# A change to a kernel

A Trainium2 kernel in raw Bass. Each change is traced through the code before it is run; then its result is given, and at the end why.

## The inputs

From the reference program:

~~~python
D_MODEL = 1024
BATCH = 1
SEQ = 512
DEPTH = 2
DEC_BATCH = 8
DEC_SEQ = 16
PAST_LEN = 1024
CHUNK = 64
A_HEADS = 16
A_HEAD_DIM = 64
A_WIDTH = A_HEADS * A_HEAD_DIM
A_DECAY_RANK = 64
A_ICLR_RANK = 64
A_GATE_RANK = 128
A_COLS = 3 * A_WIDTH + A_DECAY_RANK + A_ICLR_RANK + A_GATE_RANK
A_GN_EPS = 64e-5
B_HEADS = 4
B_KEY_DIM = 256
B_VAL_DIM = 512
B_QK_WIDTH = B_HEADS * B_KEY_DIM
B_V_WIDTH = B_HEADS * B_VAL_DIM
B_COLS = 2 * B_QK_WIDTH + 2 * B_V_WIDTH
GATE_COLS = 2 * D_MODEL
IN_COLS = A_COLS + B_COLS + GATE_COLS
FFN_HIDDEN = 4 * D_MODEL
ROPE_BASE = 10000.0
NORM_EPS = 1e-6
kernel_name = 'hybrid_rwkv7_retention_streaming_encoder_step'
_drawn_inputs = setup_inputs
def setup_inputs(seed: int = 0) -> dict:
    key = jax.random.key(seed)
    ks = jax.random.split(key, 32)
    f32 = jnp.float32
    def nrm(i, shape, scale):
        return jax.random.normal(ks[i], shape, f32) * scale
    return {
        'x_prompt': nrm(0, (BATCH, SEQ, D_MODEL), 1.0),
        'x_sample': nrm(1, (DEC_BATCH, DEC_SEQ, D_MODEL), 1.0),
        'state_shift': nrm(2, (DEPTH, DEC_BATCH, A_COLS), 1.0),
        'state_rwkv': nrm(3, (DEPTH, DEC_BATCH, A_HEADS, A_HEAD_DIM, A_HEAD_DIM), 0.3),
        'state_ret': nrm(4, (DEPTH, DEC_BATCH, B_HEADS, B_KEY_DIM, B_VAL_DIM), 0.3),
        'c_prompt': nrm(5, (BATCH, D_MODEL), 1.0),
        'c_sample': nrm(6, (DEC_BATCH, D_MODEL), 1.0),
        'ada_w': nrm(7, (DEPTH, D_MODEL, 6 * D_MODEL), 0.5 * D_MODEL ** -0.5),
        'ada_b': nrm(8, (DEPTH, 6 * D_MODEL), 0.02),
        'norm_pre': 1.0 + nrm(9, (DEPTH, 2, D_MODEL), 0.02),
        'norm_post': 1.0 + nrm(10, (DEPTH, 2, D_MODEL), 0.02),
        'w_in': nrm(11, (DEPTH, D_MODEL, IN_COLS), D_MODEL ** -0.5),
        'a_mu': jax.random.uniform(ks[12], (DEPTH, A_COLS), f32, 0.0, 1.0),
        'a_w0': jax.random.uniform(ks[13], (DEPTH, A_WIDTH), f32, -6.0, -1.0),
        'a_w2': nrm(14, (DEPTH, A_DECAY_RANK, A_WIDTH), 0.1),
        'a_a0': nrm(15, (DEPTH, A_WIDTH), 0.1),
        'a_a2': nrm(16, (DEPTH, A_ICLR_RANK, A_WIDTH), 0.5 * A_ICLR_RANK ** -0.5),
        'a_g2': nrm(17, (DEPTH, A_GATE_RANK, A_WIDTH), A_GATE_RANK ** -0.5),
        'a_kk': 0.85 + nrm(18, (DEPTH, A_WIDTH), 0.05),
        'a_ka': 1.0 + nrm(19, (DEPTH, A_WIDTH), 0.05),
        'a_rk': nrm(20, (DEPTH, A_HEADS, A_HEAD_DIM), 0.1),
        'a_ln_w': 1.0 + nrm(21, (DEPTH, A_WIDTH), 0.02),
        'a_ln_b': nrm(22, (DEPTH, A_WIDTH), 0.02),
        'w_branch_a': nrm(23, (DEPTH, A_WIDTH, D_MODEL), A_WIDTH ** -0.5),
        'w_branch_b': nrm(24, (DEPTH, B_V_WIDTH, D_MODEL), B_V_WIDTH ** -0.5),
        'w_out': nrm(25, (DEPTH, D_MODEL, D_MODEL), D_MODEL ** -0.5),
        'w_ffn_up': nrm(26, (DEPTH, D_MODEL, FFN_HIDDEN), D_MODEL ** -0.5),
        'w_ffn_down': nrm(27, (DEPTH, FFN_HIDDEN, D_MODEL), FFN_HIDDEN ** -0.5),
    }
def setup_inputs(seed=0):
    import zlib
    import numpy as np
    out = dict(_drawn_inputs(seed))
    spreads = {}
    factors = {'norm_post': 4.794, 'a_ln_w': 8.0, 'a_ln_b': 8.0}
    for name, (base, spread) in spreads.items():
        noise = np.random.default_rng([zlib.crc32(name.encode()), seed]).standard_normal(out[name].shape)
        drawn = base * np.exp(spread * noise) if base else spread * noise
        out[name] = __import__('jax').numpy.asarray(drawn.astype(out[name].dtype))
    for name, factor in factors.items():
        out[name] = (out[name] * factor).astype(out[name].dtype)
    return out
~~~

## The kernel

This version passes the check below. Parts that the changes do not touch are left out, as marked.

~~~python
import numpy as np
import concourse.bass as bass
from concourse import mybir
from contextlib import ExitStack
F32 = mybir.dt.float32
F32R = mybir.dt.float32r
ACT = mybir.ActivationFunctionType
ALU = mybir.AluOpType
D = 1024
DEPTH = 2
SEQ, DEC_B, DEC_T, PAST = 512, 8, 16, 1024
TOK = SEQ + DEC_B * DEC_T
HALF = TOK // 2
NBLK = TOK // 128
PB = SEQ // 128
KD = D // 128
# ... lines 17 to 19 left out
RH, RK, RV = 4, 256, 512
FFN = 4 * D
LEVELS = 7
S_LEVELS = 4
# ... lines 24 to 29 left out
C_LC = 896
C_HM = C_LC + 64 * LEVELS
# ... lines 32 to 44 left out
def shape_constants():
# ... lines 46 to 55 left out
    for lv in range(LEVELS - 1):
        m = 1 << lv
        low = (row // (2 * m) == col // (2 * m)) & (row // m % 2 == 1) & (col // m % 2 == 0)
        high = (row // (2 * m) == col // (2 * m)) & (row // m % 2 == 0) & (col // m % 2 == 1)
        at = C_LC if lv == 0 else C_LC + 64 + 64 * lv
        c[:, at:at + 64] = low | (row == col)
        if lv == 0:
            c[:, C_LC + 64:C_LC + 128] = high | (row == col)
# ... lines 64 to 98 left out
POINTS = {"in": 2, "v": 1, "s": 1, "y": 1, "x": 1, "t": 1, "z": 1, "lt": 0, "la": 2, "lb": 2, "lb6": 1, "uw": 1, "ca": 1, "cb": 1, "cb3": 3, "pre": 1, "pre1": 2, "pre2": 2, "post": 2, "end": 99}
# ... lines 100 to 106 left out
def jobs_of_layer():
    jobs = [("lora", 2, 8, "a"), ("rkv0", 3, 8, "a")]
    jobs += [(n, OWN_TILES[n] + 3 * (n[1].isdigit() and int(n[1]) < PAIRS - 1), 8, "a") for n in FILLS]
    jobs.append(("ba", 8, 8, "v"))
    for h in range(RH):
        jobs.append((f"bb{h}", 8, 4, "v"))
    jobs.append(("out", 8, 8, "v"))
    for f in range(8):
        jobs.append((f"up{f}", 4, 8, "a"))
        jobs.append((f"down{f}", 8, 4, "v"))
    return jobs
def number_jobs():
    start, freed_by, kt = {}, [], []
    for l in range(DEPTH):
        for name, n, k, by in jobs_of_layer():
            start[l, name] = len(freed_by)
            freed_by += [by] * n
            kt += [k] * n
    return start, freed_by, kt
def rw_groups(lv):
    return (0, 1, 2) if lv < S_LEVELS else (0, 1)
def group_blocks(g):
    return range(4 * g, min(4 * g + 4, 2 * NBLK))
TURNS = (("v", 4), ("v", 0), ("v", 1), ("v", 2), ("v", 3), ("k", 4, 0), ("k", 1, 2), ("k", 3))
STEPS = [(b, k) for b in (0, 1, 4, 5) for k in range(2)]
# ... lines 132 to 138 stand in the diff
    "ve_tr": [n for b in range(NBLK) for n in [f"s{2 * b}", f"s{2 * b + 1}"] + [f"e{b // 2}"] * (b % 2 or b == PB)],
    "ve_in": ["x0.0", "x0.1", "x0.2"] + [f"T{n}" for n in LEVEL_GROUPS],
    "ve_gn": ["yc", "var", "gr", "gm", "ya"],
    "ve_pr": ["sk", "kr", "rk", "kb", "bo", "ea", "ab"],
    "ve_ch": ["u0", "ss1", "u1", "ss2", "u2", "u4", "ss3", "um", "u3", "ss4", "snew"],
    "ac_tr": [f"t{b}" for b in range(NBLK)],
    "ac_in": ["z"] + [f"X{n}" for n in LEVEL_GROUPS] + ["uw"],
    "ac_gn": ["sq", "sd"],
    "ac_pr": ["sig0", "sig1", "sq", "nr", "ea", "exp"],
    "ac_ch": ["sT", "su", "y", "spo", "sout"],
    "pe_rt": [f"a{i}" for i in range(8)] + ["st0", "s0", "s1", "st1", "s2", "s3", "st2", "s4", "y0", "st3", "y1", "st4", "y2", "x0", "y3",
                                           "st5", "x1", "st6", "x2", "st7", "ys", "x3", "rs", "sp0", "sp1", "xs"],
    "ve_rt": ["ks", "st0", "p0", "p1", "st1", "p2", "p3", "st2", "p4", "st3", "r0", "r1", "st4", "r2", "m0", "r3", "st5", "m1", "lo0",
              "st6", "m2", "lo1", "st7", "m3", "lo2", "r4", "lo3", "m4", "lo4"],
    "ac_rt": [f"a{i}" for i in range(8)] + ["sd0", "sd1", "e0", "sd2", "e1", "sd3", "e2", "e3", "hi0", "hi1", "hi2", "sq4", "sd4", "e4", "sp0",
                                            "hi3", "sp1", "hi4"],
    "ve_ro": ["rope"],
}
ADA_N = 256
ADA_LAYER = 6 * D // ADA_N
ADA_FIRST = 2 * D // ADA_N
ADA_OUT = (0, 0, 2, 2, 2, 2, 2, 2)
ADA_POST, ADA_PRE = 4, 1
ADA_UP, ADA_DOWN = (0, 2, 2, 2, 2, 2, 2, 2), (0, 2, 2, 1, 1, 1, 1, 1)
ADA_AHEAD = ADA_FIRST + sum(ADA_OUT)
# ... lines 164 to 189 left out
def build(nc, io, outs, scratch):
    START, FREED_BY, KT = number_jobs()
    TILES = len(FREED_BY)
    PEV, VEV, ACV = marks_pe(), marks_ve(), marks_ac()
    def freed(g, by):
        return FREED_BY[:g].count(by)
    with ExitStack() as ctx:
# ... lines 197 to 203 left out
        c1 = sb("c1", NC1)
# ... lines 205 to 213 left out
        ps = ctx.enter_context(nc.psum_tensor("ps", [128, 8, 512], F32))
# ... lines 215 to 220 left out
        ident, bones, ones = c1[:, C_ID:C_ID + 128], c1[:, C_BD:C_BD + 128], c1[:, C_ONE:C_ONE + 128]
# ... lines 222 to 230 left out
        X, at = cut(0, KD * TOK, TOK)
# ... lines 232 to 247 left out
        def first_tile(n):
            at_ = KD * ADA_N * (n % 6)
            if n % 6 < 2:
                return acc[:, at_:at_ + KD * ADA_N]
# ... lines 252 to 270 left out
        SC = sc.rearrange("p (m w n) -> p m w n", w=4, n=128)
        LTI, BRT, AKT, KRT = (SC[:, :, w] for w in range(4))
        XX = AKT
# ... lines 274 to 277 left out
        XTF, at = cut(at, 2 * NBLK * 128, 128)
# ... lines 279 to 282 left out
        T1 = U.rearrange("p t (q n) -> p (t q) n", n=64)
# ... lines 284 to 319 left out
        ve_order, ac_order = sem("ve_order"), sem("ac_order")
        w_in = [sem("w_in0"), sem("w_in1")]
        hi_done, lo_done, mm_done = sem("hi_done"), sem("lo_done"), sem("mm_done")
        psum_read_a, psum_read_v = sem("psum_read_a"), sem("psum_read_v")
        tmp_used, relu_done, sq_done, up_sq = sem("tmp_used"), sem("relu_done"), sem("sq_done"), sem("up_sq")
        const_in, par_in, ada_in, x_in, ret_in, rw_in, lw_in, m_in, x_back = (
            sem("const_in"), sem("par_in"), [sem("ada_in0"), sem("ada_in1")], sem("x_in"), sem("ret_in"), sem("rw_in"),
            sem("lw_in"), [sem(f"m_in{t}") for t in range(KD)], sem("x_back"))
        sr_in = [sem(f"sr_in{i}") for i in range(3)]
        sr_out = [sem(f"sr_out{i}") for i in range(3)]
        ada_first, ct_zero = [sem(f"ada_first{n}") for n in range(ADA_FIRST)], sem("ct_zero")
        ada_used, ada_row, ada_turned = sem("ada_used"), sem("ada_row"), sem("ada_turned")
        z_out, qk_in, vg_in, sg_in = [sem("z_out0"), sem("z_out1")], sem("qk_in"), sem("vg_in"), sem("sg_in")
        x_out, m_out, rw_out, sh_out, y_out, kp_out = (
            sem("x_out"), sem("m_out"), sem("rw_out"), sem("sh_out"), sem("y_out"), sem("kp_out"))
        zero_done = sem("zero_done")
        def halves(a):
            return a.rearrange("p (h n) -> p h n", h=2)
        def five_blocks(b):
            return ps[:, b:b + 2, :].rearrange("p a n -> p (a n)")[:, 0:TOK]
        def token_sums(b):
            return ps[:, b, 448:448 + 2 * NBLK].rearrange("p (b q) -> p b q", q=2)
        def output_bank(j):
            return ps[:, 2 + 3 * (j % 2):5 + 3 * (j % 2), :].rearrange("p a (h n) -> p (a h) n", n=256)[:, 0:NBLK]
        token_rows = ps[:, 7, 384:384 + 2 * NBLK].rearrange("p (t q) -> p t q", q=2)
        def half(q):
# ... lines 346 to 351 stand in the diff
        up_v = io["w_ffn_up"].rearrange("l (k p) (c n) -> l c p k n", p=128, n=128)
        down_v = io["w_ffn_down"].rearrange("l (f k p) (c n) -> l f c p k n", p=128, k=4, n=128)
        ba_v = io["w_branch_a"].rearrange("l (k p) (c n) -> l c p k n", p=128, n=128)
        bb_v = io["w_branch_b"].rearrange("l (f k p) (c n) -> l f c p k n", p=128, k=4, n=128)
        out_v = io["w_out"].rearrange("l (k p) (c n) -> l c p k n", p=128, n=128)
        ada_v = io["ada_w"].rearrange("l (k p) (c n) -> l c p k n", p=128, n=ADA_N)
        def weight_of(l, name, i):
            if name == "lora":
                return w_in_v[l, 24 + i]
            if name == "rkv0":
                return w_in_v[l, 8 * i]
            if name == "ba":
                return ba_v[l, (i + KD - 2) % KD]
            if name == "out":
                return out_v[l, i]
            if name in FILLS:
                _, kind, i = filler(l, name)[i]
                if kind == "rkv":
                    return w_in_v[l, int(name[1]) + 1 + 8 * i]
                if i >= GATE0:
                    return w_in_v[l, 74 + i - GATE0]
                if i >= Z_ALL:
                    return w_in_v[l, 82 + i - Z_ALL]
                h, i = divmod(i, 12)
                base = 26 + 2 * h + i if i < 2 else 34 + 2 * h + i - 2 if i < 4 else 42 + 4 * h + i - 4 if i < 8 else 58 + 4 * h + i - 8
# ... lines 377 to 396 left out
        def part_of(l, name, emit, each=1):
            tiles_, units = units_in(name)
            at_ = [0]
            def point(where):
                count = POINTS[where if where in POINTS else where.rstrip("0123456789")] * each
                for _ in range(min(count, tiles_ * units - at_[0])):
                    emit(at_[0] // units, at_[0] % units)
                    at_[0] += 1
# ... lines 405 to 410 left out
        def wait_mark(eng, which, *key):
            s_, v_ = {"pe": (pe_mark, PEV), "ve": (ve_mark, VEV), "ac": (ac_mark, ACV)}[which]
            eng.wait_ge(s_, v_[key])
# ... lines 414 to 416 left out
        def _(sp):
# ... lines 418 to 439 left out
            sp.dma_start(c1[:], io["const1"]).then_inc(const_in, 16)
# ... lines 441 to 454 left out
        def _(po):
# ... lines 456 to 461 left out
            for l in range(DEPTH):
# ... lines 463 to 469 left out
                for r0, nm, col in rows:
                    src = io[nm][l]
                    src = src.rearrange("a b -> (a b)") if len(src.shape) == 2 else src
                    n = src.shape[0] // 128
                    po.dma_start(PR[r0:r0 + n, col:col + 128], src.rearrange("(t n) -> t n", n=128)).then_inc(par_in, 16)
# ... lines 475 to 485 left out
                po.dma_start(scratch["x"], X).then_inc(x_out, 16)
                wait_mark(po, "ve", l, "h0.3")
                po.wait_ge(x_out, 16 * (l + 1))
                po.memset(XTF, 0.0).then_inc(zero_done, 1)
                for p in range(PAIRS):
                    n = PAIRS * l + p
                    po.wait_ge(rw_out, 96 * n)
                    for e in range(2):
                        for q in range(2):
                            po.dma_start(SN[half(e), :, half(q)], io["state_rwkv"][l, e:DEC_B:2, 2 * p + q].rearrange("b v k -> v b k")).then_inc(rw_in, 16)
                    wait_stage(po, "ac_ch", n, "sout")
                    for q in range(2):
                        for e in range(2):
                            po.dma_start(outs[6][l, e:DEC_B:2, 2 * p + q].rearrange("b v k -> v b k"), SN[half(e), :, half(q)]).then_inc(rw_out, 16)
                        po.dma_start(outs[3][l, 0, 2 * p + q], SPO[0:64, half(q)]).then_inc(rw_out, 16)
# ... lines 501 to 503 left out
                def queries_and_keys(h):
                    po.dma_start(QK, scratch["z"][12 * h:12 * h + 4].rearrange("t p n -> p t n")).then_inc(qk_in, 16)
                    for a, src, n in HEAD_CONSTS:
                        po.dma_start(C2[:, 2 * TOK + a:2 * TOK + a + n], io["const2"][:, src + n * h:src + n * (h + 1)]).then_inc(ret_in, 16)
# ... lines 508 to 564 left out
                po.dma_start(X, scratch["x"]).then_inc(x_back, 16)
# ... lines 566 to 579 left out
            for j in range(4):
                wait_mark(po, "ac", DEPTH - 1, f"o.{j}")
                cols = slice(256 * j, 256 * j + 256)
# ... lines 583 to 587 left out
        def _(pe):
# ... lines 589 to 593 left out
            def mm(out, lhsT, rhs, start=True, stop=True):
                return pe.matmul(out, lhsT, rhs, start=start, stop=stop, skip_group_check=True)
            def tr(out, in_):
                n = in_.shape[0]
                return pe.transpose(out, in_, c1[0:n, C_ID:C_ID + n])
# ... lines 599 to 606 left out
            def ada_turn():
                m = to_turn.pop()
                pe.wait_ge(ada_row, m + 1)
                for j in range(2):
                    t = 2 * (m % ADA_LAYER) + j
                    last = mm(ps[:, turned_bank(m), NSTREAM * t:NSTREAM * t + NSTREAM], ROW[:, m % 2, 128 * j:128 * j + 128], c1[:, C_SEL:C_SEL + NSTREAM])
# ... lines 613 to 630 left out
            def gemm(l, name, parts=(), beside=None):
# ... lines 632 to 657 left out
                def tile(g, i, s):
# ... lines 659 to 663 left out
                    elif behind:
# ... lines 665 to 676 left out
            def channel_sums(mat, src, n, bank):
                for hf in range(2):
                    for i in range(n):
                        last = mm(ps[:, bank + hf, 0:HALF], mat, src[:, i, HALF * hf:HALF * hf + HALF], i == 0, i == n - 1)
# ... lines 681 to 686 left out
            def head_sums(src):
                for b in range(NBLK):
                    last = mm(token_rows[:, b], src[:, block_of(b)], c1[:, C_HM:C_HM + 2])
# ... lines 690 to 711 left out
            def prepare(l, p):
                n, ch = PAIRS * l + p, block_of(p)
                lora2 = lambda bank, q, hf: mm(ps[:, bank, 0:HALF], lw[half(q), ch], ZL[half(q), 0, HALF * hf:HALF * hf + HALF])
                if p:
                    wait_stage(pe, "ac_in", n - 1, "z")
# ... lines 717 to 735 left out
            def group_norm(l, p):
                n = PAIRS * l + p
                yield
                if p < PAIRS - 1:
                    wait_stage(pe, "ac_in", n + 1, "z")
# ... lines 741 to 757 left out
            def flat(bank, c, n):
                return ps[:, bank + c // 512, c % 512:c % 512 + n]
# ... lines 760 to 767 left out
            def rwkv(l, p):
# ... lines 769 to 774 left out
                for b in range(NBLK):
                    if b >= 2:
                        W("ac_tr", f"t{b - 2}")
                    elif b == 0 and p:
                        wait_stage(pe, "ac_ch", n - 1, "y")
                    for j, src in enumerate((kk, ic, k_b, v_b)):
                        last = tr(ps[:, 6 + b % 2, block_of(j)], src[:, block_of(b)])
                    M(last, "pe_tr", f"t{b}")
                    bank = 2 if b % 2 else 4
                    if b >= 2:
                        W("ve_tr", f"s{2 * b - 3}")
                    elif p and b == 0:
                        wait_stage(pe, "ve_ch", n - 1, "snew")
                    elif p:
                        wait_stage(pe, "ac_ch", n - 1, "spo")
                        wait_stage(pe, "ac_ch", n - 1, "sout")
                    for w, src in enumerate((ic, k_b)):
                        for q in range(2):
                            last = mm(ps[:, bank + q, 256 * w:256 * w + 256], src[half(q), block_of(b)], KR2[p % 2][half(q), :, block_of(b)])
                    M(last, "pe_tr", f"s{b}")
                    point(f"t{b}" if b < PB else "z")
                W("ac_tr", f"t{PB}")
                W("ve_tr", f"s{2 * NBLK - 1}")
                for m in range(2 * NBLK):
                    last = mm(flat(5, 64 * m, 64), AKT[:, m], TOKB[:, 4 * (m // 2) + 3, half(m % 2)])
                M(last, "pe_in", "z")
                point("z")
                next(side, None)
                for g in range(3):
                    W("ve_tr", f"e{g}")
                    for m in group_blocks(g):
                        for d in range(2):
                            last = mm(ps[half(d), 2 + g, 64 * (m % 4):64 * (m % 4) + 64], LTI[half(d), m, half(d)], ident[half(d), half(d)])
# ... lines 808 to 842 stand in the diff
                W("ac_in", f"X{S_LEVELS - 1}.2")
                for g in (0, 1):
                    W("ac_in", f"X{LEVELS - 1}.{g}")
                for m in range(2 * NBLK):
                    b, q = m // 2, m % 2
                    mm(ps[:, 2 + q, 64 * b:64 * b + 64], XTF[:, m], Z_[:, m], b == 0, True)
                for m in range(2, 2 * NBLK):
                    b, q = m // 2, m % 2
                    last = mm(ps[half(q), 4, block_of(b)] if b < PB else ps[half(q), 7, 0:128], TOKB[:, 4 * b, half(q)], XTF[:, m])
                M(last, "pe_in", "uw")
                point("uw")
                next(side, None)
                W("ac_in", "uw")
                for c in range(PB):
                    if c:
                        W("ve_ch", f"ss{c}")
                        for q in range(2):
                            last = mm(ps[:, 2 + q, 64 * c:64 * c + 64], WT[half(q), c], SS[half(q), :], False, True)
                        M(last, "pe_ch", f"u{c}")
                        if c == 2:
                            W("ac_ch", "su")
                            for q in range(2):
                                last = mm(ps[:, 2 + q, 64 * PB:64 * PB + 64], SU[half(q), :], ident[half(q), half(q)], False, True)
                            M(last, "pe_ch", "us")
                        for q in range(2):
                            mm(ps[half(q), 7, block_of(c)], SS[half(q), :], r_b[half(q), block_of(c)], False, False)
                    for q in range(2):
                        mm(ps[half(q), 4, 0:64], TOKB[:, 4 * c + 2, half(q)], TOKB[:, 4 * c + 3, half(q)], True, False)
                    for q in range(2):
                        mm(ps[half(q), 7, block_of(c)], TOKB[:, 4 * c + 3, half(q)], KRT[:, 2 * c + q], c == 0, False)
# ... lines 873 to 875 left out
                    for q in range(2):
                        last = mm(ps[half(q), 4, 0:64], TOKB[:, 4 * c + 1, half(q)], U[:, c, half(q)], False, True)
                    M(last, "pe_ch", f"new{c}")
                    for q in range(2):
                        last = mm(ps[half(q), 7, block_of(c)], U[:, c, half(q)], BRT[:, 2 * c + q], False, True)
# ... lines 881 to 889 left out
                    if c == 1:
                        W("ac_ch", "sT")
                        for b in range(DEC_B):
                            for q in range(2):
                                last = mm(ps[half(q), 6, 32 * b:32 * b + 32], STS[half(q), b // 2, b % 2], WRS[half(q), b // 4, b % 4], b == 0, True)
                        M(last, "pe_ch", "su")
                    if c == 3:
                        sample = ps[:, 6, 0:256].rearrange("p (b n) -> p b n", n=2 * DEC_T)[:, :, DEC_T:2 * DEC_T]
                        W("ve_ch", "um")
                        for q in range(2):
                            mm(sample[half(q)], TOKB[:, 4 * PB + 3, half(q)], KRT[:, 2 * PB + q], False, False)
                        for q in range(2):
                            last = mm(sample[half(q)], U[:, PB, half(q)], BRT[:, 2 * PB + q], False, True)
# ... lines 903 to 905 left out
                        for w, src in ((1, UM), (2, VM)):
                            for q in range(2):
                                for r in range(4):
                                    rows = slice(32 * r, 32 * r + 32)
                                    last = mm(ps[half(q), 2 + r, 0:128], TOKB[rows, 4 * PB + w, half(q)], src[rows, q], w == 1, w == 2)
# ... lines 911 to 921 left out
            def retention(l, h):
# ... lines 923 to 926 left out
                def bank(u):
                    return 5 + u % 3
                def step(j):
# ... lines 930 to 943 left out
                    for s in range(2):
                        b = b0 + 2 * s
                        rows = slice(32 * (b // 2), 32 * (b // 2) + 32)
                        last = mm(ps[:, 2 + s, :], KSP[rows, b % 2, 128 * k:128 * k + 128], VT[rows, PB])
                    M(last, f"st{j}")
                def scores(b):
                    m = SEQ - 128 * b if b < PB else 128
                    for j in range(2):
                        last = mm(ps[:, bank(8 + b), 0:m], QK[:, 2 + j, block_of(b)], QK[:, j, 128 * b:128 * b + m], j == 0, j == 1)
                    M(last, f"s{b}")
                def values(b):
                    at_ = 0
                    for j in range(b + 1):
                        c = at_ + 128 * (b - j)
                        last = mm(ps[:, bank((13, 14, 15, 17)[b]), :], PT[:, c:c + 128], VT[:, j], j == 0, j == b)
                        at_ += SEQ - 128 * j
                    M(last, f"y{b}")
                def turn_back(b, u):
                    for v in range(4):
                        last = tr(ps[:, bank(u), block_of(v)], YT[:, b % 3, block_of(v)])
                    M(last, f"x{b}" if b < PB else "xs")
                def prompt_state(k, u):
                    for b in range(PB):
                        last = mm(ps[:, bank(u), :], KP[:, b, 128 * k:128 * k + 128], VT[:, b], b == 0, b == PB - 1)
# ... lines 968 to 971 left out
                for i, (what, *blocks) in enumerate(TURNS):
                    if i >= 3:
                        W("ac_rt", f"a{i - 3}")
                    elif h and i == 2:
                        wait_stage(pe, "ve_rt", n - 1, "m4")
                    elif h:
# ... lines 978 to 981 left out
                    for b in blocks:
                        for j in range(4 if what == "v" else 2):
                            last = tr(ps[:, bank(i), 128 * c:128 * c + 128], (VY[:, j] if what == "v" else QK[:, 2 + j])[:, block_of(b)])
# ... lines 985 to 1034 left out
                for half_ in range(2):
                    for v in range(2):
                        last = mm(ps[half(v), 4, 256 * half_:256 * half_ + 256], PT[:, 1280 + 64 * half_:1280 + 64 * half_ + 64],
# ... lines 1038 to 1044 left out
                M(mm(ps[:, 2, 0:2], c1[:, C_PM:C_PM + 128], RQ[:, PB:PB + 2]), "rs")
# ... lines 1046 to 1053 left out
            def spread_root(l, name, tag, bank):
                wait_mark(pe, "ve", l, "rs" + tag)
                for b in range(NBLK):
                    last = tr(five_blocks(bank)[:, block_of(b)], RT[:, b, 0:1].to_broadcast([128, 128]))
# ... lines 1058 to 1084 left out
            for l in range(DEPTH):
                if l == 0:
# ... lines 1087 to 1094 left out
                    for b in range(NBLK):
                        if b == 4:
                            wait_mark(pe, "ac", l, "x0")
# ... lines 1098 to 1125 left out
                gemm(l, "out", [(l, f"ms{j}") for j in range(4)], (lambda i: ada(ADA_OUT[i])) if l == 0 else None)
# ... lines 1127 to 1152 left out
            for j in range(4):
# ... lines 1154 to 1156 left out
                for b in range(NBLK):
                    for k in range(2):
                        last = tr(output_bank(j)[:, b, 128 * k:128 * k + 128], X[:, 2 * j + k, block_of(b)])
                mark(last, DEPTH - 1, f"o.{j}")
        @block.scalar
        def _(ac):
            mark_n, order_n = [0], [0]
            def do(out, in_, f=ACT.Copy, **kw):
                order_n[0] += 1
                ac.activation(out, in_, f, **kw).then_inc(ac_order, 1)
                ac.wait_ge(ac_order, order_n[0])
# ... lines 1168 to 1185 left out
            def modulation(first, end):
                ac.wait_ge(ada_turned, end)
                t0, t1_ = (2 * (m % ADA_LAYER) for m in (first, end - 1))
                cols = slice(NSTREAM * t0, NSTREAM * (t1_ + 2))
                do(mod[:, cols], ps[:, turned_bank(first), cols])
            def gemm(l, name, beside=None):
                g0, n, kt = START[l, name], *next((j[1], j[2]) for j in jobs_of_layer() if j[0] == name)
                t0 = 32 * l + (4 * int(name[2:]) if name[:2] == "up" else 0)
                def tile(g, i, s):
                    par_ = i % 2 if isinstance(i, int) else (s - g0) % 2
                    if FREED_BY[g0] == "a":
                        ac.wait_ge(mm_done, g + 1)
                        src = two_banks(2 * s)
                        if name == "lora":
                            ac.activation(halves(ZL[:, i]), src, ACT.Copy).then_inc(psum_read_a, 1)
                        elif name.startswith("rkv"):
                            ac.activation(halves(RAW[:, i]), src, ACT.Copy).then_inc(psum_read_a, 1)
                        else:
                            if i + t0 >= 2:
                                ac.wait_ge(tmp_used, i + t0 - 1)
                            ac.activation(halves(TM[:, par_]), src, ACT.Relu).then_inc(psum_read_a, 1)
# ... lines 1207 to 1250 left out
            def squares(l, tag, ready=None):
                for j in range(4):
                    two = slice(2 * j, 2 * j + 2)
                    if ready:
                        ready(j)
                    do(S1[:, two], X[:, two], ACT.Square)
# ... lines 1257 to 1295 left out
            def prepare(l, p):
                n = PAIRS * l + p
                col = lambda c: par[:, c + p:c + p + 1]
                lo_, hi_ = slice(0, HALF), slice(HALF, TOK)
# ... lines 1300 to 1348 left out
                if p:
                    yield from group_norm(l, p - 1)
                else:
                    for _ in range(8):
                        yield
                if p < PAIRS - 1:
                    yield from prepare(l, p + 1)
            def rwkv(l, p):
                n = PAIRS * l + p
                W = lambda stage, name: wait_stage(ac, stage, n, name)
                M = lambda stage, name: done(stage, n, name)
                point, side = evictions_of(l, f"f{p}"), beside_of(l, p)
                for b in range(NBLK):
                    W("pe_tr", f"t{b}")
                    do(TOKB[:, 4 * b:4 * b + 4], ps[:, 6 + b % 2, :].rearrange("p (t n) -> p t n", n=128))
                    M("ac_tr", f"t{b}")
                    point(f"t{b}" if b < PB else "z")
                W("pe_in", "z")
                do(Z_.rearrange("p m n -> p (m n)"), five_blocks(5))
                M("ac_in", "z")
                point("z")
                next(side, None)
                point("lt")
                next(side, None)
                for lv in range(1, LEVELS):
# ... lines 1374 to 1392 stand in the diff
                W("pe_in", "uw")
                by_stream = lambda a: a.rearrange("p (m b t) -> p m b t", m=2, t=DEC_T)
                do(WT[:, 1:PB], ps[:, 4, 128:512].rearrange("p (t n) -> p t n", n=128))
                do(WRS[:, :, :, 0:DEC_T], by_stream(ps[:, 7, 0:128]))
                do(WRS[:, :, :, DEC_T:2 * DEC_T], by_stream(RR[:, p % 2, SEQ:TOK]))
                M("ac_in", "uw")
                point("uw")
                next(side, None)
                for c in range(PB):
                    point(f"ca{c}")
                    next(side, None)
                    if c == 0:
                        W("pe_ch", "sT")
                        for e in range(2):
                            do(STS[:, 2 * e:2 * e + 2], ps[:, 5 + e, 0:256].rearrange("p (m e v) -> p m e v", e=2, v=64))
                        M("ac_ch", "sT")
                    if c == 1:
                        W("pe_ch", "su")
                        do(SU.rearrange("p (b t) -> p b t", t=DEC_T), ps[:, 6, 0:256].rearrange("p (b n) -> p b n", n=2 * DEC_T)[:, :, 0:DEC_T])
                        M("ac_ch", "su")
                    if c == 3:
                        W("pe_ch", "y")
                        if p:
                            wait_stage(ac, "ve_gn", n - 1, "ya")
                            ac.wait_ge(ya_lo, PAIRS * l + min(p, 4))
# ... lines 1418 to 1433 left out
            def retention(l, h):
# ... lines 1435 to 1439 left out
                def bank(u):
# ... lines 1441 to 1446 left out
                def root(b, u):
# ... lines 1448 to 1450 left out
                    do(YT[:, b % 3], bank(u), ACT.Square, accum_out=RQ[:, b:b + 1])
                    do(RQ[:, b:b + 1], RQ[:, b:b + 1], ACT.Sqrt, scale=1.0 / RV, bias=c1[:, C_EPS:C_EPS + 1])
                    M(f"sd{b}")
                def scaled(b, u):
                    W("ve_rt", f"r{b}")
                    if b == 3:
                        W("pe_rt", "x0")
                    do(YT[:, b % 3], bank(u), scale=RQ[:, b:b + 1])
# ... lines 1459 to 1463 left out
                for i, (what, *blocks) in enumerate(TURNS):
# ... lines 1465 to 1469 left out
                    if what == "v":
                        do(VT[:, blocks[0]], bank(i))
                    else:
                        for j, b in enumerate(blocks):
                            src = bank(i)[:, RK * j:RK * j + RK]
                            if b == PB:
                                do(KPS, src)
                            else:
                                do(KP[:, b], src, scale=H_KP[:, b:b + 1])
# ... lines 1479 to 1520 left out
                do(RQ[:, PB:PB + 2], ps[:, 2, 0:2], ACT.Sqrt, scale=1.0 / RV, bias=c1[:, C_EPS:C_EPS + 1])
# ... lines 1522 to 1528 left out
                do(YT[:, 2], bank(21))
# ... lines 1530 to 1534 left out
                do(YT[:, 0], bank(22))
# ... lines 1536 to 1541 left out
            for l in range(DEPTH):
                if l == 0:
# ... lines 1544 to 1553 left out
                    for b in range(NBLK):
                        wait_mark(ac, "pe", l, f"x{b}")
                        do(X[:, :, 128 * b:128 * b + 128], ps[:, 2 * (b % 4):2 * (b % 4) + 2, :].rearrange("p a (t n) -> p (a t) n", n=128))
# ... lines 1557 to 1643 left out
        def _(ve):
# ... lines 1645 to 1650 left out
            ts = lambda o, a, s1, s2, o0, o1=ALU.bypass: after(ve.tensor_scalar(o, a, s1, s2, o0, o1) if s2 is not None else ve.tensor_scalar(o, a, s1, None, o0))
# ... lines 1652 to 1667 left out
            def gemm(l, name, beside=None):
# ... lines 1669 to 1672 left out
                def tile(g, i, s):
                    par_ = i % 2 if isinstance(i, int) else (s - g0) % 2
                    src = two_banks(2 * s)
                    if name[:2] in ("bb", "ou", "do"):
                        ve.wait_ge(mm_done, g + 1)
                        dst = halves((ACC if name[0] == "b" else S1)[:, i])
                        if name[-1] == "0" or name == "out":
                            ve.tensor_copy(dst, src).then_inc(psum_read_v, 1)
                        else:
                            ve.wait_ge(psum_read_v, i + (freed(g0, "v") - 7))
                            ve.tensor_tensor(dst, src, dst, ADD).then_inc(psum_read_v, 1)
                    elif name[:2] == "up":
# ... lines 1685 to 1706 left out
            def inverse_root(l, tag, pe_name, bank):
                wait_mark(ve, "pe", l, pe_name)
                ts(RT, token_sums(bank), 1.0 / D, EPS, MUL_, ADD)
# ... lines 1710 to 1718 left out
            def of_stream(w):
                return w[:, :, 1:NSTREAM, None].to_broadcast([128, 2, DEC_B, DEC_T])
            ALL_SCALES = tuple((2 * w + post, 24 * w + 8 + 8 * post, (P_POST if post else P_PRE) + 8 * w, post) for w in range(2) for post in range(2))
            def modulated(l, name, tiles_, scales):
                wait_mark(ve, "ac", l, name)
                a, b = tiles_
                tt(MOD[:, a:b], MOD[:, a:b], par[:, P_ADA + a:P_ADA + b, None].to_broadcast([128, b - a, NSTREAM]), ADD)
                for which, t, g, post in scales:
                    gain = par[:, g:g + 8, None].to_broadcast([128, KD, NSTREAM])
# ... lines 1728 to 1731 left out
            def pre_norm(l, tag, w, pe_name, before=None):
# ... lines 1733 to 1737 left out
                for j in range(5):
                    if j < 4:
                        two = slice(2 * j, 2 * j + 2)
                        tt(S1[:, two], X[:, two], RS[:, None, :].to_broadcast([128, 2, TOK]), MUL_)
# ... lines 1742 to 1744 left out
                    if j:
                        wait_mark(ve, "ac", l, f"hi{tag}.{j - 1}")
                        two = slice(2 * j - 2, 2 * j)
                        tt(H[1][:, two], S1[:, two], H[0][:, two].bitcast(F32), SUB)
                        mark(l, f"h{tag}.{j - 1}")
            def post_norm(l, tag, w, pe_name, done):
                inverse_root(l, tag, pe_name, 1)
                wait_mark(ve, "pe", l, pe_name + "b")
                for j in range(4):
                    two = slice(2 * j, 2 * j + 2)
                    tt(S1[:, two], S1[:, two], five_blocks(0)[:, None, :].to_broadcast([128, 2, TOK]), MUL_)
                    for t in (2 * j, 2 * j + 1):
                        stt(X[:, t, 0:SEQ], S1[:, t, 0:SEQ], MUL[:, 2 * w + 1, t, 0:1], X[:, t, 0:SEQ], MUL_, ADD)
                    tt(by_stream(S1[:, two]), by_stream(S1[:, two]), of_stream(MUL[:, 2 * w + 1, two]), MUL_)
                    tt(by_stream(X[:, two]), by_stream(X[:, two]), by_stream(S1[:, two]), ADD)
# ... lines 1760 to 1773 left out
            def widen(out, rows):
                after(ve.tensor_copy(out.rearrange("p (b q n) -> p b q n", b=NBLK, q=2), rows[:, :, :, None].to_broadcast([128, NBLK, 2, 64])))
# ... lines 1776 to 1785 left out
            def prepare(l, p):
# ... lines 1787 to 1800 left out
                after(ve.tensor_tensor_scan(cu, c1[:, C_RM:C_RM + TOK], lam, 0.0, MUL_, ADD))
# ... lines 1802 to 1817 left out
                tt(cp, cp, MID[:, :, None].to_broadcast([128, PB, 128]), SUB)
# ... lines 1819 to 1880 left out
            def rwkv(l, p):
                n = PAIRS * l + p
                W = lambda stage, name: wait_stage(ve, stage, n, name)
                M = lambda stage, name: done(stage, n, name)
                point, side = low_parts_of(l, f"f{p}"), beside_of(l, p)
                for b in range(NBLK):
                    bank = 2 if b % 2 else 4
                    W("pe_tr", f"s{b}")
                    masks = c1[:, C_SU:C_SU + 512].rearrange("p (t s n) -> p t s n", t=2, n=128)[:, :, int(b == PB)]
                    for q in range(2):
                        m = 2 * b + q
                        tt(SC[:, m].rearrange("p (w t) n -> p w t n", t=2), ps[:, bank + q, :].rearrange("p (w t n) -> p w t n", w=2, n=128),
                           masks[:, None, :, :].to_broadcast([128, 2, 2, 128]), MUL_)
                        M("ve_tr", f"s{m}")
                    if b % 2 or b == PB:
                        g = b // 2
                        ms = slice(4 * g, 2 * b + 2)
                        tt(LTI[:, ms], LTI[:, ms], ident[:, None, :].to_broadcast([128, 2 * b + 2 - 4 * g, 128]), ADD)
                        M("ve_tr", f"e{g}")
                    point(f"t{b}" if b < PB else "z")
                point("z")
                next(side, None)
                for g in range(3):
                    k = 2 if g == 2 else 4
                    ms = slice(4 * g, 4 * g + k)
# ... lines 1906 to 1912 stand in the diff
                    M("ve_in", f"x0.{g}")
                point("lt")
                next(side, None)
                for lv in range(1, LEVELS):
                    for g in rw_groups(lv):
                        W("pe_in", f"T{lv}.{g}")
                        k = 2 if g == 2 else 4
                        src = ps[:, 2 + g, 0:64 * k].rearrange("p (t n) -> p t n", n=64)
                        if lv == LEVELS - 1:
                            after(ve.tensor_copy(T1[64:128, 4 * g:4 * g + k], src[64:128]))
                        else:
                            c = C_LC + 64 + 64 * lv
                            tt(T1[:, 4 * g:4 * g + k], src, c1[:, None, c:c + 64].to_broadcast([128, k, 64]), MUL_)
                        M("ve_in", f"T{lv}.{g}")
                    point(f"la{lv}")
                    next(side, None)
                    point(f"lb{lv}")
                    next(side, None)
                point("uw")
                next(side, None)
                parity = c1[:, None, C_EP:C_EP + 2, None].to_broadcast([128, 2, 2, 64])
                by_parity = lambda a: a.rearrange("p q (e v) -> p q e v", v=64)
                both = lambda a: a.rearrange("p (q v) -> p q v", v=64)[:, :, None, :].to_broadcast([128, 2, 2, 64])
                def take(c):
                    after(ve.tensor_copy(U[:, c].rearrange("p (q v) -> p q v", v=64), ps[:, 2:4, 64 * c:64 * c + 64]))
                    M("ve_ch", f"u{c}")
                F = FP[:, p % 2]
                W("pe_in", "uw")
# ... lines 1941 to 1969 left out
                tt(TNS, TNS, PCS[:, p % 2].rearrange("p (m e) -> p m e", e=2)[:, :, :, None].to_broadcast([128, 4, 2, 64]), MUL_)
                M("ve_ch", "snew")
                point("end")
            def rope(l, h):
# ... lines 1974 to 1976 left out
                for j in (0, 2):
                    for hf in range(2):
                        sl = slice(HALF * hf, HALF * hf + HALF)
# ... lines 1980 to 1991 left out
                for e in range(2):
                    for k in range(2):
                        tt(QDP[:, k, e:DEC_B:2, DEC_T * e:DEC_T * e + DEC_T], QK[:, k, SEQ:TOK].rearrange("p (b t) -> p b t", t=DEC_T)[:, e:DEC_B:2],
                           H_QD[:, None, :].to_broadcast([128, 4, DEC_T]), MUL_)
                done("ve_ro", n, "rope")
                yield
            def sums_of(l, name, each):
                g0, units = START[l, name], units_in(name)[1]
                def beside(i, q):
# ... lines 2001 to 2004 left out
                    if q == units - 1:
# ... lines 2006 to 2012 left out
                        elif name == "bb0":
# ... lines 2014 to 2021 left out
            def retention(l, h, own_turning):
# ... lines 2023 to 2029 left out
                def bank(u):
# ... lines 2031 to 2036 left out
                def masked(b):
                    W("pe_rt", f"s{b}")
                    m = SEQ - 128 * b if b < PB else 128
                    at_ = sum(SEQ - 128 * j for j in range(b))
                    tt(PT[:, at_:at_ + m], bank(8 + b)[:, 0:m], H_MW[:, 0:m] if b < PB else H_MS, MUL_)
# ... lines 2042 to 2047 left out
                def gated(b, u):
# ... lines 2049 to 2051 left out
                    tt(SG[:, :, block_of(b)], bank(u).rearrange("p (t n) -> p t n", n=128), SG[:, :, block_of(b)], MUL_)
# ... lines 2053 to 2118 left out
                for i in range(2):
                    spread = lambda a: a[:, :, SEQ + 64 * i:SEQ + 64 * i + 64].rearrange("p (v c) n -> p c v n", c=2)
                    tt(spread(SG), bank(23)[:, 256 * i:256 * i + 256].rearrange("p (c v n) -> p c v n", c=2, v=2), spread(SG), MUL_)
# ... lines 2122 to 2127 left out
            for l in range(DEPTH):
# ... lines 2129 to 2179 left out
                def low_part(j):
                    wait_mark(ve, "ac", l, f"mh{j}")
                    tt(H[1][:, 2 * j:2 * j + 2], ACC[:, 2 * j:2 * j + 2], H[0][:, 2 * j:2 * j + 2].bitcast(F32), SUB)
                    mark(l, f"ms{j}")
# ... lines 2184 to 2217 left out
def program(nc, shapes):
    io = {n: nc.dram_tensor(f"in_{n}_dram", s, F32, kind="ExternalInput").ap() for n, s in shapes.items()}
# ... lines 2220 to 2232 left out
~~~

## The check

Each version is built for the chip and then run in the instruction-level simulator with its race detector on. The run must end, and the outputs must be finite and agree with the reference within bounds. A version can fail by a data race, a semaphore race, a deadlock, NaN or inf, wrong values, a read of memory that it has not written, or a refusal by the build. The simulator fills memory that was never written with NaN and refuses most reads of bytes that still belong to an earlier tile. The race detector takes semaphore waits and drains, with what follows from them, as order. Queue order serves between TensorE's matmuls and transposes, except in the row-tile case below; on another engine it does not order a compute instruction's write after an earlier compute instruction's read, whatever the distance. It also counts as data races, when nothing orders them, two engines on one PSUM bank and 32-partition quadrant, reads included; two matmuls from different row tiles of one tiling mode into one bank and quadrant; and two Pool instructions in which different Q7 cores both read or both write the same 16 partitions, the cores being counted from each operand's start partition. A wait on an engine's compute instruction covers its earlier compute instructions. Most reads of SBUF or PSUM bytes last written under another tensor's name are refused, padding included.

## Change 1, to the kernel above

~~~diff
--- before.py
+++ after.py
@@ -132,7 +132,7 @@
 LEVEL_GROUPS = [f"{lv}.{g}" for lv in range(1, LEVELS) for g in rw_groups(lv)]
 STAGES = {
     "pe_tr": [f"{w}{b}" for b in range(NBLK) for w in "ts"],
-    "pe_in": ["z", "lt0", "lt1", "lt2"] + [f"{w}{lv}.{g}" for lv in range(1, LEVELS) for w in "TX" for g in rw_groups(lv)] + ["uw"],
+    "pe_in": ["z", "lt0", "lt1", "lt2"] + [f"{w}{lv}.{g}" for lv in range(1, LEVELS) for w in "TX" for g in rw_groups(lv) if w == "T" or g < 2] + ["uw"],
     "pe_gn": ["gn1", "rows", "over", "gate"],
     "pe_pr": ["wi0", "wi1", "ss", "kb", "bs"],
     "pe_ch": ["new0", "sT", "u1", "new1", "su", "u2", "us", "new2", "u3", "new3", "y", "snew", "spo", "sout"],
@@ -346,6 +346,12 @@
             return slice(64 * q, 64 * q + 64)
         def block_of(b):
             return slice(128 * b, 128 * b + 128)
+        def side_of(m, d):
+            return half(1 - d) if m // 4 == 1 else half(d)
+        def level_products(g, k):
+            if g != 1:
+                return ps[:, 2 + g, 0:128 * k].rearrange("p (t w n) -> p t w n", w=2, n=64)
+            return ps[:, 3:5, :].rearrange("p a n -> p (a n)")[:, 0:1024].rearrange("p (w t n) -> p t w n", w=4, n=64)[:, :, 0::3]
         def two_banks(b):
             return ps[:, b:b + 2, 0:HALF]
         w_in_v = io["w_in"].rearrange("l (k p) (c n) -> l c p k n", p=128, n=128)
@@ -808,35 +814,66 @@
                     M(last, "pe_in", f"lt{g}")
                 point("lt")
                 next(side, None)
+                def product_t(m, d):
+                    to = slice(64 * (m % 4), 64 * (m % 4) + 64)
+                    return mm(ps[side_of(m, d), 2 + m // 4, to], LTI[half(d), m, half(d)], XX[half(d), m, 0:64])
+                def product_x(m, d):
+                    s_, at_ = side_of(m, d), 64 * (m % 4) if m // 4 == 1 else 128 * (m % 4)
+                    return mm(ps[half(d), 2 + m // 4, at_:at_ + 64], XX[s_, m, 64:128], T1[s_, m])
+                def product_xt(m, d):
+                    s_ = side_of(m, d)
+                    bank, at_ = (4, 256 + 64 * (m % 4)) if m // 4 == 1 else (2 + m // 4, 128 * (m % 4) + 64)
+                    return mm(ps[s_, bank, at_:at_ + 64], T1[s_, m], XX[s_, m, 64:128])
+                def in_fours(lv, what, products):
+                    ends = {}
+                    for i in range(4):
+                        for of, g, ds in products:
+                            for d in ds:
+                                ends[g] = of(4 * g + i, d)
+                            if i == 3 and of is products[-1][0]:
+                                M(ends[g], "pe_in", f"{what}{lv}.{g}")
                 for lv in range(1, LEVELS):
-                    for g in rw_groups(lv):
-                        if lv == 1:
-                            W("ve_in", f"x0.{g}")
-                        else:
+                    if lv == LEVELS - 1:
+                        for g in rw_groups(lv):
                             W("ac_in", f"X{lv - 1}.{g}")
-                        for m in group_blocks(g):
-                            to = slice(64 * (m % 4), 64 * (m % 4) + 64)
-                            if lv == LEVELS - 1:
-                                last = mm(ps[64:128, 2 + g, to], LTI[0:64, m, 64:128], XX[0:64, m, 0:64])
-                                continue
-                            for d in range(2):
-                                last = mm(ps[half(d), 2 + g, to], LTI[half(d), m, half(d)], XX[half(d), m, 0:64])
-                        M(last, "pe_in", f"T{lv}.{g}")
+                            for m in group_blocks(g):
+                                last = mm(ps[64:128, 2 + g, 64 * (m % 4):64 * (m % 4) + 64], LTI[0:64, m, 64:128], XX[0:64, m, 0:64])
+                            M(last, "pe_in", f"T{lv}.{g}")
+                    else:
+                        for g in rw_groups(lv):
+                            if lv == 1:
+                                W("ve_in", f"x0.{g}")
+                            else:
+                                W("ac_in", f"X{lv - 1}.{g}")
+                            if g == 1:
+                                in_fours(lv, "T", ((product_t, 0, (0, 1)), (product_t, 1, (0, 1))))
+                            elif g == 2:
+                                for m in group_blocks(2):
+                                    for d in range(2):
+                                        last = product_t(m, d)
+                                M(last, "pe_in", f"T{lv}.2")
                     point(f"la{lv}")
                     next(side, None)
-                    for g in rw_groups(lv):
-                        W("ve_in", f"T{lv}.{g}")
-                        for m in group_blocks(g):
-                            at_ = 128 * (m % 4)
-                            if lv == LEVELS - 1:
+                    if lv == LEVELS - 1:
+                        for g in rw_groups(lv):
+                            W("ve_in", f"T{lv}.{g}")
+                            for m in group_blocks(g):
                                 last = mm(ps[0:64, 2 + g, 64 * (m % 4):64 * (m % 4) + 64], T1[64:128, m], XTF[64:128, m, 64:128])
-                                continue
-                            ends = g == 2 and lv == S_LEVELS - 1
-                            for d in range(0 if ends else 1 if lv == LEVELS - 2 else 2):
-                                mm(ps[half(d), 2 + g, at_:at_ + 64], XX[half(d), m, 64:128], T1[half(d), m])
-                            for d in range(2):
-                                last = mm(ps[half(d), 2 + g, at_ + 64:at_ + 128], T1[half(d), m], XX[half(d), m, 64:128])
-                        M(last, "pe_in", f"X{lv}.{g}")
+                            M(last, "pe_in", f"X{lv}.{g}")
+                    else:
+                        W("ve_in", f"T{lv}.0")
+                        W("ve_in", f"T{lv}.1")
+                        if 2 in rw_groups(lv):
+                            W("ve_in", f"T{lv}.2")
+                            for m in group_blocks(2):
+                                for d in range(2 if lv < S_LEVELS - 1 else 0):
+                                    product_x(m, d)
+                                for d in range(2):
+                                    product_xt(m, d)
+                        elif lv == S_LEVELS:
+                            W("ac_in", f"X{lv - 1}.2")
+                        ds = (0,) if lv == LEVELS - 2 else (0, 1)
+                        in_fours(lv, "X", ((product_x, 0, ds), (product_x, 1, ds), (product_xt, 0, (0, 1)), (product_xt, 1, (0, 1))))
                     point(f"lb{lv}")
                     next(side, None)
                 W("ac_in", "z")
@@ -1374,19 +1411,19 @@
                     point(f"la{lv}")
                     next(side, None)
                     for g in rw_groups(lv):
-                        W("pe_in", f"X{lv}.{g}")
+                        W("pe_in", f"X{lv}.{min(g, 1)}")
                         ms = slice(4 * g, 2 * NBLK if g == 2 else 4 * g + 4)
                         k = 2 if g == 2 else 4
-                        src = ps[:, 2 + g, 0:128 * k].rearrange("p (t n) -> p t n", n=128)
+                        src = level_products(g, k)
                         if lv == LEVELS - 1:
                             do(XTF[0:64, ms, 64:128], ps[0:64, 2 + g, 0:64 * k].rearrange("p (t n) -> p t n", n=64))
                         elif lv == LEVELS - 2 or g == 2 and lv == S_LEVELS - 1:
                             if g != 2:
-                                do(XX[0:64, ms, 0:64], src[0:64, :, 0:64])
+                                do(XX[0:64, ms, 0:64], src[0:64, :, 0])
                             for d in range(2):
-                                do(XTF[half(d), ms, half(d)], src[half(d), :, 64:128])
+                                do(XTF[half(d), ms, half(d)], src[side_of(4 * g, d), :, 1])
                         else:
-                            do(XX[:, ms], src)
+                            do(XX[:, ms].rearrange("p t (w n) -> p t w n", w=2), src)
                         M("ac_in", f"X{lv}.{g}")
                     point(f"lb{lv}")
                     next(side, None)
@@ -1906,7 +1943,7 @@
                     if g == 0:
                         W("pe_in", "z")
                     for d in range(2):
-                        tt(XX[half(d), ms, 64:128], LTI[half(d), ms, half(d)], c1[half(d), None, C_LC + 64:C_LC + 128].to_broadcast([64, k, 64]), MUL_)
+                        tt(XX[side_of(4 * g, d), ms, 64:128], LTI[half(d), ms, half(d)], c1[half(d), None, C_LC + 64:C_LC + 128].to_broadcast([64, k, 64]), MUL_)
                     W("pe_in", f"lt{g}")
                     tt(XX[:, ms, 0:64], ps[:, 2 + g, 0:64 * k].rearrange("p (t n) -> p t n", n=64),
                        c1[:, None, C_LC:C_LC + 64].to_broadcast([128, k, 64]), MUL_)
~~~

### Trace

1. The diff, hunk by hunk.
- Hunk 1: `pe_in` loses the marks `X{lv}.2`.
- Hunk 2: adds `side_of` (halves swapped for m = 4..7, group 1) and `level_products` (group 1 is viewed across banks 3 and 4).
- Hunk 3: TensorE interleaves groups 0 and 1 through `in_fours`. Group 1's T goes to the swapped half of bank 3, its x product to bank 3 columns 0:256, its xt product to bank 4 columns 256:512. Group 2's X products move ahead of the fours. The waits on `ve_in` and `ac_in` are regrouped.
- Hunk 4: ScalarE waits on `X{lv}.{min(g, 1)}` and reads through `level_products` and `side_of`.
- Hunk 5: VectorE writes `XX[side_of(4 * g, d), ms, 64:128]` from `LTI[half(d)]`.

2. Mark counts. The list for lv 1..3 is T.0, T.1, T.2, X.0, X.1. For lv 4..6 it is T.0, T.1, X.0, X.1.
- T phase: `products[-1][0]` is `product_t`, so at i = 3 both T.0 and T.1 are marked. T.2 follows.
- X phase: only the `product_xt` entries mark, X.0 then X.1.
- Level 6 keeps its own marks for g = 0, 1.
- ScalarE names only X.0 and X.1.
Emission matches the list, and no removed name is waited on.

3. `level_products(1, 4)`. Banks 3:5 flatten to 1024 columns, split as w = 4, t = 4, n = 64. `0::3` keeps w = 0 (bank 3, columns 0:256) and w = 3 (flat 768:1024, which is bank 4, columns 256:512). These match `product_x` and `product_xt` for m = 4..7, at 64·(m%4) and 256 + 64·(m%4). Shapes are [128, 4, 2, 64] on both sides of `do`. Group 2 has k = 2 and uses bank 4 columns 0:256, disjoint from group 1's xt.

4. Values for group 1. With s = half(1−d):
- `XX[s, m, 64:128]` holds block d transposed.
- `product_t` puts block d's T on partitions s, and VectorE copies all 128 partitions into `T1`.
- `product_x` contracts `XX[s]` with `T1[s]` into `half(d)`, where `product_t` reads `XX[half(d), m, 0:64]` at the next level.
- `product_xt` lands on s and is copied back to `XX[s, m, 64:128]`.
- At lv 5, `src[side_of(4, d), :, 1]` goes to `XTF[half(d), ms, half(d)]`, which undoes the swap.
The T mask is applied by partition. `row` is defined in left-out lines. The passing code uses the same 64 columns for both diagonal blocks, so the mask must be equal on both halves. At lv 5 `ds = (0,)` writes bank 3 partitions 0:64, and only `src[0:64, :, 0]` is read. The values hold.

5. Hunk 5 operands. Both SBUF inputs start at `half(d)`, and only the output start differs. The Trainium skill, "VectorE: DVE Perf Modes", says the back end compares the start partitions of the inputs. These agree. `XX` columns 64:128 of m = 4..7 are still written on all 128 partitions.

6. Row tiles into one bank and quadrant. The row tile is the start partition of the operands, and the column tile is the output half.
- T phase: bank 2 half d comes from row d. Bank 3 half 1−d comes from row d.
- X phase: bank 2 half d comes from row d, for both products. Bank 3 half d comes from row 1−d. Bank 4 half s comes from row s (group 1's xt), and group 2 also writes bank 4 half d from row d.
Within a phase each bank and quadrant has one row tile. This is why xt moved to bank 4.

Across phases, bank 3 half 0 goes from row 1 (T) to row 1 (x), and bank 4 keeps its row. From `lt1` (row d into half d) to T at lv 1 (row 1−d), the chain `lt1` → VectorE → `x0.1` → `W("ve_in", "x0.1")` gives the order. At lv 6, T writes bank 3 partitions 64:128 from row 0 after `X5.1`. X writes partitions 0:64 from row 1 after `T6.1`. All are ordered.

7. `start=True` on every product clears bits only. Nothing accumulates, and the neighbouring data stays.

8. Banks 2 and 3 against readers.
- At lv 1..5, T of level lv is emitted at g == 1, after waits on `X{lv-1}.0` and `.1` (or `x0.0`, `x0.1`). ScalarE's reads of both banks are finished.
- VectorE reads bank 2 after T.0 while TensorE writes only banks 3 and 4.
- At lv 1..5, X starts after `T.0` and `T.1`.
- X.0 is on `product_xt(3, 1)`. After it come only `product_xt(7, ·)` into bank 4, so ScalarE's read of bank 2 is safe, and all reads of `XX` m 0..3 come earlier.
- ScalarE's write of `XX` m 4..7 follows X.1, the last matmul.

9. Bank 4, lv 1..3.
- T.2 writes it after `X{lv-1}.2`. ScalarE marks that after its g = 1 read of bank 4, in order.
- VectorE reads it after T.2. The X phase waits on `T{lv}.2` before any write to bank 4.
- ScalarE reads bank 4 for g = 1 and g = 2 only after X.1, which covers group 2's earlier matmuls.
At lv 1, VectorE's read of bank 4 (`x0.2`) precedes T1.2 through `W("ve_in", "x0.2")`.

10. Bank 4, lv 4..6.
- At lv 3 ScalarE's g = 2 reads of bank 4 come after the mark `X3.1`. The lv 4 T phase writes only banks 2 and 3.
- The lv 4 xt writes to bank 4 could meet those reads. `elif lv == S_LEVELS: W("ac_in", f"X{lv - 1}.2")` orders them.
- At lv 5, ScalarE's lv 4 read of bank 4 is covered by the wait on `X4.1` in the T phase.
- The `uw` matmuls into bank 4 follow the waits on `X6.g`, which cover ScalarE's lv 5 reads.
- At lv 6 `src` is built but unused.

11. Other users of bank 4 columns 256:512. The `point` fillers and `side` generators run between phases. Their bank use lies in left-out lines and is not traced. At lv 1..3 bank 4 already held live group 2 data across `la` and `lb`. At lv 4 and 5 it is newly live from the X phase until ScalarE's read. The printed side lines refer to `ac_in z` and to bank 7 (`token_rows`). No printed line writes bank 4 there.

12. Deadlock. TensorE waits on `x0.0` and `x0.1`, which need only `z` and `lt`. T marks need only earlier `ac_in` marks. VectorE's T marks need TensorE's T marks, all emitted before `la`. ScalarE's X waits need `X.1`, which needs only VectorE's T marks and, at lv 4, the mark `X3.2`. Relative to the `point` calls, each wait stays in its old segment. The wait on `X3.2` refers to a mark made before ScalarE's `lb3`. No cycle forms.

13. Weighing. Marks, row tiles, layouts and bank orders all close on printed lines. The riskiest new access is `product_xt` of group 1 into bank 4 at lv 4, closed by `W("ac_in", f"X{lv - 1}.2")`. The remaining doubt is unseen use of bank 4 at lv 4 and 5. The version is expected to pass.

Verdict before the run: it passes the check (chance of passing: 80 in 100).

### Result

The version passed the check. It also gave the right result on a Trainium2 chip.

## Why change 1 passed

A near version failed with a data race:

~~~text
PsumBankConflict: PSUM bank conflict (core 0): PE WRITE(ps) and the earlier Activation READ(ps) both use PSUM bank 4, partitions 64-95, and nothing orders them: the earlier instruction is Activation instruction #89 and engine PE is only synchronized with Activation instructions through #87.
Prior Instruction I-31563 : ACT Activation wait:S[ac_order]>=62 out=[dt.float32@scr_set+1326420:[[20508, 64], [128, 2], [1, 64]]] in=[dt.float32@ps_set+264256:[[4096, 64], [128, 2], [1, 64]], 0, 1, 0] func=ActivationFunctionType.Copy  update:S[ac_order]++1
[cut]
~~~

From that version to this one:

~~~diff
--- before.py
+++ after.py
@@ -864,5 +864,4 @@
                         W("ve_in", f"T{lv}.0")
                         W("ve_in", f"T{lv}.1")
-                        ds = (0,) if lv == LEVELS - 2 else (0, 1)
                         if 2 in rw_groups(lv):
                             W("ve_in", f"T{lv}.2")
@@ -872,4 +871,6 @@
                                 for d in range(2):
                                     product_xt(m, d)
+                        elif lv == S_LEVELS:
+                            W("ac_in", f"X{lv - 1}.2")
                         ds = (0,) if lv == LEVELS - 2 else (0, 1)
                         in_fours(lv, "X", ((product_x, 0, ds), (product_x, 1, ds), (product_xt, 0, (0, 1)), (product_xt, 1, (0, 1))))
~~~

The change sends group 1's `product_xt` to bank 4 at every level up to 5. In the earlier kernel, TensorE's level products left bank 4 alone after lv 3, and `W("ac_in", f"X{S_LEVELS - 1}.2")` before the `uw` matmuls was enough.

At lv 4 the T phase waits only on `X3.0` and `X3.1`. ScalarE's two group 2 reads of bank 4 come after the mark `X3.1`. The line `elif lv == S_LEVELS: W("ac_in", f"X{lv - 1}.2")` orders them before the new writes, and the near version lacks it.

In the message, I-31563 reads from 264256 = 64·4096 + 4·512 + 64. That is partition 64, bank 4, column 64, two blocks 128 apart, which matches `src[side_of(4 * g, d), :, 1]` for g = 2, d = 1 at lv 3. The write is likely `product_xt(4, 0)`, the first bank 4 matmul of lv 4, on partitions 64:128, columns 256:320.

The read covers columns 64:128 and 192:256, so no byte is shared. The rule comes from the message and from the Trainium skill, "PSUM — Partial Sum Buffer": two engines on one bank and 32-partition quadrant collide even at different addresses. The near version on a chip: not run.

The trace in hindsight. Step 10 decided it: it found ScalarE's group 2 reads of bank 4 after the mark `X3.1` and closed them against the lv 4 xt writes with `W("ac_in", f"X{lv - 1}.2")`, the line the near version lacks. Step 4 inferred that the T mask is equal on both partition halves, although `row` is defined in left-out lines. Step 11 left the bank use of the fillers and side generators untraced. The correct values, in the simulator and on the chip, settle step 4's inference. The clean race detector run settles step 11's doubt for the check.

To carry over. When a change moves matmul output into a PSUM bank that another group uses only at some loop levels, check the first level after that group drops out. Where the two share a 32-partition quadrant and nothing else orders them, the new writer needs a wait that covers that group's last read, even where the columns are disjoint.
